# A change to a kernel

A Trainium2 kernel in raw Bass. Each change is traced through the code before it is run; then its result is given, and at the end why.

## The inputs

From the reference program:

~~~python
D_MODEL = 1024
BATCH = 1
SEQ = 512
DEPTH = 1
GRID_W = 64
CTX_LEN = 256
MIX_WIDTH = D_MODEL
FOURIER_HEAD_DIM = 64
FOURIER_WIDTH = MIX_WIDTH // 4
FOURIER_HEADS = FOURIER_WIDTH // FOURIER_HEAD_DIM
SSD_WIDTH = MIX_WIDTH - FOURIER_WIDTH
SSD_HEAD_DIM = 64
SSD_HEADS = SSD_WIDTH // SSD_HEAD_DIM
SSD_GROUPS = 4
SSD_STATE = 128
GROUP_STATE = SSD_GROUPS * SSD_STATE
CONV_WIDTH = 3
CHUNK = 128
D_FF = 2816
N_MOD = 9
MACARON_WEIGHT = 0.5
EPS = 1e-6
CONV_DIM = GROUP_STATE + SSD_WIDTH + GROUP_STATE
PROJ_WIDTH = FOURIER_WIDTH + SSD_WIDTH + CONV_DIM + 2 * SSD_HEADS
DEPTH_2 = 2
HEAD_DIM = 64
BLOCK = 128
ROPE_THETA = 10000.0
FOX_HEADS = 8
DSA_HEADS = 8
IDX_HEADS = 4
IDX_DIM = 64
DSA_TOPK_MAX = 256
RET_HEADS = 8
SWA_Q_HEADS = 8
SWA_KV_HEADS = 2
SWA_WINDOW = 128
N_BRANCH = 4
BRANCH_WIDTH = 8 * HEAD_DIM
N_IN = sum(COL_SIZES)
_drawn_inputs = setup_inputs
def setup_inputs(seed=0):
    out = dict(first_inputs(seed))
    for name, value in second_inputs(seed + 1).items():
        if name != "x":
            out[name + "_2"] = value
    return out
def setup_inputs(seed=0):
    import zlib
    import numpy as np
    out = dict(_drawn_inputs(seed))
    spreads = {}
    factors = {'conv_b': 2.938,
     'd_skip': 3.075,
     'forget_bias_2': 40.416,
     'ret_norm_2': 6.945,
     'attn_sinks_2': 97.107,
     'ffn_norm_2': 3.054,
     'conv_b_2': 5.849,
     'final_norm_2': 21.71}
    for name, (base, spread) in spreads.items():
        noise = np.random.default_rng([zlib.crc32(name.encode()), seed]).standard_normal(out[name].shape)
        drawn = base * np.exp(spread * noise) if base else spread * noise
        out[name] = jnp.asarray(drawn.astype(out[name].dtype))
    for name, factor in factors.items():
        out[name] = (out[name] * factor).astype(out[name].dtype)
    return out
~~~

## The kernel

This version passes the check below. Parts that the changes do not touch are left out, as marked.

~~~python
from contextlib import ExitStack
import numpy as np
import concourse.bass as bass
from concourse import mybir
F32 = mybir.dt.float32
F32R = mybir.dt.float32r
ALU = mybir.AluOpType
ACT = mybir.ActivationFunctionType
AX = mybir.AxisListType
D = 1024
L = 512
LC = 256
FF = 2816
NH = 12
# ... lines 15 to 17 left out
Z0, C0, XS0, B0, DT0 = 256, 1024, 1536, 2304, 2816
QA, KA, VA, FA, QB, KB, VB, QI, KI, WI, QC, KC, VC, GC, QD, KD, VD, GT = (
    0, 512, 1024, 1536, 1544, 2056, 2120, 2184, 2440, 2504, 2508, 3020, 3532, 4044, 4556, 5068, 5196, 5324)
def plan():
    s = []
    def fm(key, pieces):
        s.append((key, tuple(pieces), 0, 8, sum(p[3] for p in pieces)))
    def cols(key, name, i, at, n):
        for c in range(0, n, 128):
            fm(key, [(name, i, at + c, 128)])
    def tm(key, pieces):
        n = sum(p[3] for p in pieces)
        if 8 * n <= CAP:
            s.append((key, tuple(pieces), 0, 8, n))
        else:
            s.append((key, tuple(pieces), 0, 4, n))
            s.append((key, tuple(pieces), 4, 4, n))
    def ffn(n, g_name, g_at, u_name, u_at, d_name, i):
        for g in range(2):
            for j in range(11 * g, 11 * g + 11):
                fm(n, [(g_name, i, g_at + 128 * j, 128)])
                fm(n, [(u_name, i, u_at + 128 * j, 128)])
            for m in range(8):
                s.append((n, ((d_name, i, 128 * m, 128),), 11 * g, 6, 128))
                s.append((n, ((d_name, i, 128 * m, 128),), 11 * g + 6, 5, 128))
# ... lines 43 to 53 stand in the diff
        w2 = "w_in_2"
        def branch(n):
            if n == 0:
                cols("gt", w2, l, GT, 1024)
                after_first()
            for m in range(0, 8, 2):
                if n > 0:
                    cols("gt", w2, l, GT + 1024 * n + 128 * m, 256)
                s.append(("br", (("w_branch_2", (l, n), 128 * m, 256),), 0, 4, 256))
        def after_first():
            cols("qd", w2, l, QD, 512)
            cols("kc", w2, l, KC, 512)
            tm("vc", [(w2, l, VC, 256)])
            tm("vc", [(w2, l, VC + 256, 256)])
        cols("qi", w2, l, QI, 256)
        fm("kbi", [(w2, l, KI, 64), (w2, l, KI, 64)])
        fm("kbi", [(w2, l, KB, 64), (w2, l, KB, 64)])
        tm("vbwf", [(w2, l, VB, 64), (w2, l, WI, 4), (w2, l, FA, 8)])
# ... lines 72 to 88 left out
def offsets(stream):
    at, where, out = 0, {}, []
    for _, pieces, k0, nk, nc_ in stream:
# ... lines 92 to 110 left out
CAT = {}
_n = 0
for _k, _w in CON:
    CAT[_k] = _n
# ... lines 115 to 154 left out
class Eng:
# ... lines 156 to 162 left out
    def do(self, fn, after=(), inc=True):
        self.wait(after)
        if not inc:
            fn(self.e)
            return None
        self.n += 1
        fn(self.e).then_inc(self.sem, 1)
        return (self.sem, self.n)
    def now(self):
        return (self.sem, self.n)
# ... lines 173 to 191 left out
class Ring:
    def __init__(self, aps):
        self.slots, self.i = [Slot(a) for a in aps], 0
    def take(self):
        for _ in self.slots:
            s = self.slots[self.i % len(self.slots)]
            self.i += 1
            if not s.out:
                s.out = True
                return s
        raise AssertionError("all slots of a ring are held")
def chain(*gens):
    for g in gens:
        yield from g
def program(nc, WS, AW, XT, CT, FW, PR, CN, OUT):
    STREAM = plan()
    OFF, _ = offsets(STREAM)
    ctx = ExitStack()
    names = [0]
    def sbuf(stack, shape, dt=F32):
        names[0] += 1
        return stack.enter_context(nc.sbuf_tensor(f"b{names[0]}", shape, dt))
    with ctx:
        def sem(n):
            return ctx.enter_context(nc.semaphore(n))
        P = Eng(nc.tensor, sem("s_pe"))
        A = Eng(nc.scalar, sem("s_act"))
        V = Eng(nc.vector, sem("s_dve"))
        G = Eng(nc.gpsimd, sem("s_pool"))
        S = Eng(nc.sync, sem("s_sp"))
# ... lines 222 to 226 left out
        def pool(fn, after):
            return G.do(fn, [after, G.now()])
        def dma(eng, out, in_, after=()):
            k = didx[0] % ND
            didx[0] += 1
            eng.wait([after, (dsem[k], dcount[k])] if dcount[k] else after)
            dcount[k] += 16
            eng.e.dma_start(out, in_).then_inc(dsem[k], 16)
            return (dsem[k], dcount[k])
# ... lines 236 to 239 left out
        HH = sbuf(ctx, [128, 8, L], F32R)
        HL = sbuf(ctx, [128, 8, L], F32R)
# ... lines 242 to 249 left out
        T = Ring([sbuf(ctx, [128, 512]) for _ in range(5)])
        TB = Ring([sbuf(ctx, [128, 512]) for _ in range(5)])
        PSt = [ctx.enter_context(nc.psum_tensor(f"ps{i}", [128, 512], F32)) for i in range(8)]
        PS = Ring(PSt[0:6])
        PY = Ring(PSt[6:8])
        def pv(name, i=0, n=1):
            return par[:, PAT[name] + i:PAT[name] + i + n]
        st = {"dma": 0, "split": 0, "use": 0}
        raw_tok, raw_free, split_tok, split_free = {}, [[] for _ in range(NR)], {}, [[] for _ in range(NS)]
        def pump_dma(limit):
            while st["dma"] < min(limit, len(STREAM)):
                c = st["dma"]
                _, _, _, nk, n = STREAM[c]
                k = c % NR
                S.wait(raw_free[k])
# ... lines 265 to 268 left out
        def pump_split(limit):
            while st["split"] < min(limit, len(STREAM)):
                c = st["split"]
                _, _, _, nk, n = STREAM[c]
# ... lines 273 to 283 left out
        def next_w(key):
# ... lines 285 to 287 left out
            _, _, k0, nk, n = STREAM[c]
# ... lines 289 to 297 left out
        def barrier():
            t = [e.now() for e in (P, A, V, G) if e.n] + [(dsem[k], dcount[k]) for k in range(ND) if dcount[k]]
            for e in (P, A, V, G):
                e.wait(t)
            return t
        bg = {"gen": None, "rate": 0.0, "due": 0.0}
        def tick(us):
            gen = bg["gen"]
            if gen is None:
                return
            bg["due"] += us * bg["rate"]
            while bg["due"] >= 1.0:
                bg["due"] -= 1.0
# ... lines 311 to 322 stand in the diff
            t = None
            for k in ks:
                a = after(k)
                for n, (u, v) in enumerate(((0, 0), (0, 1), (1, 0))):
                    begin, end = first and k == ks[0] and n == 0, k == ks[-1] and n == 2
                    t = P.do(lambda e: e.matmul(ps, lhs(k)[u], rhs(k)[v], start=begin, stop=last and end),
                             [a, ps_free if begin else None], inc=end)
                if k != ks[-1]:
                    tick(3 * ps.shape[-1] / 2400.0)
            tick(3 * ps.shape[-1] / 2400.0)
            return t
        def fm_tile(key, nk, src, rdy, N):
            b, k = PS.take(), 0
            while k < nk:
                w = next_w(key)
                t = mm3(b[:, 0:N], b.free, lambda i: (w.hi[:, i - k, :], w.lo[:, i - k, :]), src,
                        list(range(k, k + w.nk)), lambda i: [w.tok, rdy[i]], k == 0, k + w.nk == nk)
# ... lines 340 to 342 left out
        def lin_fm(key, count, src, rdy, N, evac, nk=8):
            for m in range(count):
                b, t = fm_tile(key, nk, src, rdy, N)
                evac(m, b, t)
                yield
        def lin_tm(key, count, src, rdy, nb, evac):
            for c in range(count):
                banks, k = [PS.take() for _ in range(nb)], 0
                while k < 8:
                    w = next_w(key)
                    for tb in range(nb):
                        b = banks[tb]
                        t = mm3(b[:, 0:w.n], b.free,
                                lambda i: tuple(x[:, 128 * tb:128 * tb + 128] for x in src(i)),
                                lambda i: (w.hi[:, i - k, :], w.lo[:, i - k, :]), list(range(k, k + w.nk)),
                                lambda i: [w.tok, rdy[i]], k == 0, k + w.nk == 8)
                        if tb == nb - 1:
                            done_w(w, t)
                        if k + w.nk == 8:
                            evac(c, tb, b, t)
                    k += w.nk
                yield
        def split(hi, lo, x, after, scale=1.0):
            a = A.do(lambda e: e.activation(hi, x, ACT.Copy, scale=scale), after)
            v = V.do(lambda e: e.scalar_tensor_tensor(lo, x, scale, hi.bitcast(F32), ALU.mult, ALU.subtract)
                     if scale != 1.0 else e.tensor_tensor(lo, x, hi.bitcast(F32), ALU.subtract), [after, a])
            return [a, v]
# ... lines 370 to 372 left out
        class Norm:
            def __init__(self, N, n=8):
                self.b, self.N, self.n, self.i, self.held = PY.take(), N, n, 0, None
            def add(self, tile, tok):
# ... lines 377 to 380 left out
            def flush(self):
                if self.held is None:
                    return
                q, a = self.held
                self.held = None
                i = self.i
                self.i += 1
                self.p = P.do(lambda e: e.matmul(self.b[:, 0:self.N], ones, q[:, 0:self.N], start=(i == 0),
                                                 stop=(i == self.n - 1)), [a, c_tok, self.b.free if i == 0 else None])
                q.free = [self.p]
# ... lines 391 to 396 left out
        def prenorm(tiles, toks, N, gain, shift, free, out, HH, HL):
# ... lines 398 to 402 left out
            for i in range(8):
# ... lines 404 to 408 left out
                else:
                    a = A.do(lambda e: e.activation(HH[:, i, 0:N], q[:, 0:N], ACT.Identity, bias=shift(i)),
                             [v, free, m_tok])
                    v2 = V.do(lambda e: e.scalar_tensor_tensor(
# ... lines 413 to 419 left out
        def addnorm(dst, dtoks, tiles, toks, N, gain, nr, out):
            r, t = nr.finish()
            for i in range(8):
# ... lines 423 to 425 left out
                v2 = V.do(lambda e: e.tensor_tensor(dst[i], dst[i], q[:, 0:N], ALU.add), [v, dtoks[i]])
# ... lines 427 to 431 left out
        def src_of(hi, lo, N):
            return lambda k: (hi[:, k, 0:N], lo[:, k, 0:N])
        hsrc = src_of(HH, HL, L)
# ... lines 435 to 444 left out
        def ada(ring, blocks):
            pend, todo = [], [(n, kp) for n in blocks for kp in range(4)]
            def load():
                if todo:
                    n, kp = todo.pop(0)
                    s = ring.take()
                    pend.append((n, kp, s, dma(S, s[:, :], AW[4 * n + kp], s.free)))
            for _ in range(len(ring.slots)):
                load()
            while pend:
                n, kp, s, tk = pend.pop(0)
# ... lines 456 to 487 left out
        def shift(idx, which):
            return lambda i: mod[:, 8 * idx + i, which:which + 1]
        def gain(i):
            return lambda t: gn[:, i, t:t + 1]
        def parg(name, at=0):
            return lambda t: pv(name, at + t)
        def ffn(key, ph, Y, ytok, src, rdy, N, conv=None, norm=None):
            hh = sbuf(ph, [128, 11, N], F32R)
            hl = sbuf(ph, [128, 11, N], F32R)
            for g in range(2):
                hr = []
                for j in range(11):
# ... lines 500 to 510 left out
                    else:
# ... lines 512 to 521 left out
                        v1 = taps(bg, tg, q, jj)
# ... lines 523 to 525 left out
                        v2 = taps(b, t, h, jj + 22)
# ... lines 527 to 544 left out
        def softplus(x, tmp, after):
            ab, u, w, d = tmp
            v = V.do(lambda e: e.tensor_scalar(ab, x, -1.0, None, ALU.mult), after)
            v = V.do(lambda e: e.tensor_tensor(ab, ab, x, ALU.min), [v])
            a = A.do(lambda e: e.activation(u, ab, ACT.Exp), [v])
            v = V.do(lambda e: e.tensor_scalar(w, u, 1.0, None, ALU.add), [a])
            a = A.do(lambda e: e.activation(ab, w, ACT.Ln), [v])
            v = V.do(lambda e: e.tensor_scalar(d, w, -1.0, 1e-30, ALU.add, ALU.max), [v])
            v = V.do(lambda e: e.reciprocal(w, d), [v, a])
            v = V.do(lambda e: e.tensor_tensor(ab, ab, w, ALU.mult), [v, a])
            v = V.do(lambda e: e.tensor_tensor(ab, ab, u, ALU.mult), [v])
            v = V.do(lambda e: e.scalar_tensor_tensor(d, u, -0.5, u, ALU.mult, ALU.mult), [v])
            v = V.do(lambda e: e.tensor_tensor(d, d, u, ALU.add), [v])
            v = V.do(lambda e: e.tensor_tensor(d, d, ab, ALU.max), [v])
            return V.do(lambda e: e.scalar_tensor_tensor(x, x, 0.0, d, ALU.max, ALU.add), [v])
        def conv_silu(out, b, t, ch, N, after):
            w0, w1, w2 = (pv("conv_w", 14 * r + ch) for r in range(3))
            o = T.take()
            a = A.do(lambda e: e.activation(o[:, 0:N], b[:, 0:N], ACT.Identity, bias=pv("conv_b", ch), scale=w1),
                     [t, o.free])
            v = V.do(lambda e: e.scalar_tensor_tensor(o[:, 1:N], b[:, 0:N - 1], w0, o[:, 1:N], ALU.mult, ALU.add), [a])
            v = V.do(lambda e: e.scalar_tensor_tensor(o[:, 0:N - 1], b[:, 1:N], w2, o[:, 0:N - 1], ALU.mult, ALU.add),
                     [v])
            b.free = [v]
            a = A.do(lambda e: e.activation(out, o[:, 0:N], ACT.Silu), [v, after])
            o.free = [a]
            return a
        def turn(dst, src, nb, after):
            b = PS.take()
            for i in range(nb):
                p = P.do(lambda e: e.transpose(b[:, 128 * i:128 * i + 128], src[:, 128 * i:128 * i + 128], ident),
                         [after, b.free if i == 0 else None, c_tok], inc=(i == nb - 1))
            a = A.do(lambda e: e.activation(dst, b[:, 0:128 * nb].rearrange("p (i n) -> p i n", i=nb), ACT.Copy), [p])
            b.free = [a]
            return a, p
        def upto(strip, j, lo, n, ofs=0):
            at = 385 + lo - 128 * j + ofs
            return strip[:, at:at + n]
        pump_dma(NR)
        x = tiles_of(X)
        with ExitStack() as ph:
# ... lines 586 to 590 left out
            barrier()
        cstk = ExitStack()
        CX = sbuf(cstk, [128, 8, LC])
        HC = sbuf(cstk, [128, 8, LC], F32R)
        LW = sbuf(cstk, [128, 8, LC], F32R)
        dcx = dma(A, CX[:, :, :], CT.rearrange("p (t n) -> p t n", t=8))
        cx = tiles_of(CX)
        rdyc = []
        ystk = ExitStack()
        yx, ytx = sbuf(ystk, [128, 8, L]), [None] * 8
        with ExitStack() as ph:
            ring = Ring([sbuf(ph, [128, 1024]) for _ in range(2)])
            nx = Norm(L)
            def side():
                yield from prenorm(cx, [dcx] * 8, LC, gain(6), shift(0, 1), [], rdyc, HC, LW)
                yield from ada(ring, range(4, 18))
# ... lines 607 to 612 left out
            barrier()
        toks, rdy = [], []
        with ExitStack() as ph:
            yc, ytc = sbuf(ph, [128, 8, LC]), [None] * 8
            hold = {}
            def side():
                yield from addnorm(x, [d2] * 8, tiles_of(yx), ytx, L, gain(1), nx, toks)
                yield from prenorm(x, toks, L, gain(2), shift(3, 0), [P.now()], rdy, HH, HL)
                hold["n"] = Norm(LC)
            class Late:
                def add(self, tile, tok):
                    hold["n"].add(tile, tok)
            run(ffn("ffn1c", ph, yc, ytc, src_of(HC, LW, LC), rdyc, LC, norm=Late()), side(), 0.3)
            toks_c = []
            run(addnorm(cx, [dcx] * 8, tiles_of(yc), ytc, LC, gain(7), hold["n"], toks_c))
            barrier()
        ystk.close()
        mx = ExitStack()
        h0 = sbuf(mx, [128, 2, 4, 192])
        nalog = sbuf(mx, [128, 24])
        dt = sbuf(mx, [128, 4, 24])
# ... lines 634 to 646 stand in the diff
        with ExitStack() as ph:
            strips = sbuf(ph, [128, 1800])
            cdt = sbuf(ph, [128, 2, 24])
            cda = sbuf(ph, [128, 2, 24])
            wg = sbuf(ph, [128, 2, 24])
            tmp = sbuf(ph, [128, 4, 4, 24])
            xw = sbuf(ph, [128, 2, 2, 192])
# ... lines 654 to 756 stand in the diff
                a = conv_silu(o[:, 0:LC], b, t, 4 + m, LC, o.free)
                dst = xt[:, :, 128 * m:128 * m + 128] if m < 6 else bt[:, :, 128 * (m - 6):128 * (m - 6) + 128]
                a2, p = turn(dst, o, 2, a)
                o.free = [p]
                tt.append(a2)
            def csums():
                v = softplus(cdt[:, :, :], [tmp[:, i, 0:2, :] for i in range(4)], cdts)
                for i in range(2):
                    v = V.do(lambda e: e.tensor_tensor(cda[:, i, :], cdt[:, i, :], nalog[:, :], ALU.mult), [v])
                yield
                for i in range(2):
                    for d, (strip, js, o) in enumerate(((sb_, range(i, 2), 1), (sf, range(0, i + 1), -1))):
                        js = list(js)
                        b = PS.take()
                        for j in js:
                            p = P.do(lambda e: e.matmul(b[:, 0:12], upto(strip, j, 128 * i, 128, o),
                                                        cda[:, j, 12 * d:12 * d + 12],
                                                        start=(j == js[0]), stop=(j == js[-1])),
                                     [v, b.free if j == js[0] else None])
                        a = A.do(lambda e: e.activation(wg[:, i, 12 * d:12 * d + 12], b[:, 0:12], ACT.Exp), [p])
# ... lines 777 to 784 stand in the diff
                    for i in range(2):
                        for r in range(3):
                            h = 3 * g + r
                            v = V.do(lambda e: e.tensor_scalar(
                                xw[:, d, i, 64 * r:64 * r + 64], xt[:, i, 64 * h:64 * h + 64],
                                wg[:, i, 12 * d + h:12 * d + h + 1], None, ALU.mult), [sums_tok["w"], tt, pfree[d]])
                    b = PS.take()
                    for i in range(2):
                        p = P.do(lambda e: e.matmul(b[:, 0:192], bt[:, i, 128 * g:128 * g + 128], xw[:, d, i, :],
                                                    start=(i == 0), stop=(i == 1)), [v, tt, b.free if i == 0 else None])
                    pfree[d] = [p]
# ... lines 796 to 818 stand in the diff
        def group(g):
            gt_[g] = []
            for i in range(4):
                b = PS.take()
                p = P.do(lambda e: e.matmul(b[:, :], bT[:, g, 128 * i:128 * i + 128], cT[:, g, :],
                                            start=True, stop=True), [btt[g], ct[g], b.free])
                a = A.do(lambda e: e.activation(gg[:, i, :], b[:, :], ACT.Copy), [p, gfree[0]])
                b.free = [a]
                gt_[g].append(a)
        def head(h):
            g, r, hp = h // 3, h % 3, h % 2
            if hp == 0:
                ybs[h // 2] = PY.take()
            yb = ybs[h // 2]
            art = []
            for d in range(2):
                b = PS.take()
                for n, part in enumerate((arh, arl)):
                    p = P.do(lambda e: e.matmul(b[:, :], idr[0:12, h:h + 1].to_broadcast([12, 128]), part[:, d, :],
                                                start=(n == 0), stop=(n == 1)),
                             [sums_tok["row", d], i_tok, b.free if n == 0 else None], inc=n == 1)
                a = A.do(lambda e: e.activation(ar[:, hp, d, :], b[:, :], ACT.Copy), [p, arfree[hp]])
                b.free = [a]
# ... lines 842 to 848 stand in the diff
            state["art", h] = art
        def u1(h, i):
            hp, hf, hb = h % 2, h, 12 + h
            lo, hi = 128 * i, 128 * i + 128
            q, dg = TB.take(), TB.take()
            art = state["art", h]
            V.do(lambda e: e.scalar_tensor_tensor(dg[:, 0:128], ar[:, hp, 0, lo:hi], acol[:, i, hf:hf + 1], mf,
                                                  ALU.subtract, ALU.add), [art, act_, dm, dg.free])
            v = V.do(lambda e: e.scalar_tensor_tensor(dg[:, 128:256], ar[:, hp, 1, lo:hi], acol[:, i, hb:hb + 1], mb,
                                                      ALU.subtract, ALU.add))
            al = None
            if i > 0:
                al = A.do(lambda e: e.activation(q[:, 0:lo], ar[:, hp, 1, 0:lo], ACT.Exp, bias=nacol[:, i, hb:hb + 1]),
                          [art, act_, q.free])
            if i < 3:
                al = A.do(lambda e: e.activation(q[:, hi:512], ar[:, hp, 0, hi:512], ACT.Exp,
                                                 bias=nacol[:, i, hf:hf + 1]), [art, act_, q.free])
# ... lines 866 to 868 left out
        def u2(h, i):
# ... lines 870 to 872 left out
            m_ = T.take()
            v = V.do(lambda e: e.tensor_scalar(dg[:, 0:128], dg[:, 256:384], dt[:, i, hf:hf + 1], None, ALU.mult), [a])
            if i > 0:
                V.do(lambda e: e.scalar_tensor_tensor(m_[:, 0:lo], q[:, 0:lo], dt[:, i, hb:hb + 1], gg[:, i, 0:lo],
                                                      ALU.mult, ALU.mult), [al, m_.free, gt_[h // 3]])
            v = V.do(lambda e: e.scalar_tensor_tensor(dg[:, 0:128], dg[:, 384:512], dt[:, i, hb:hb + 1], dg[:, 0:128],
                                                      ALU.mult, ALU.add), [v])
            if i < 3:
                w = V.do(lambda e: e.scalar_tensor_tensor(m_[:, hi:512], q[:, hi:512], dt[:, i, hf:hf + 1],
                                                          gg[:, i, hi:512], ALU.mult, ALU.mult),
                         [al, m_.free, gt_[h // 3]])
            v = V.do(lambda e: e.tensor_tensor(dg[:, 0:128], dg[:, 0:128], gg[:, i, lo:hi], ALU.mult),
                     [v, gt_[h // 3]])
            v = V.do(lambda e: e.scalar_tensor_tensor(m_[:, lo:hi], ident, pv("dskip", h), dg[:, 0:128],
                                                      ALU.mult, ALU.add), [v, m_.free])
            q.free = dg.free = [v]
            gfree[0] = [v]
            state[h, i] = (m_, v)
        def u3(h, i):
# ... lines 892 to 922 stand in the diff
                q = TB.take()
                a = A.do(lambda e: e.activation(q[:, :], sz[:, 3 * hf_ + i, :], ACT.Square),
                         [ztoks[3 * hf_ + i], q.free])
                sq.append((q, a))
            done = []
            for o, seq in enumerate([[(0, 0, 128, 0, 128, True, False), (1, 0, 64, 0, 128, False, True)],
                                     [(0, 0, 128, 0, 64, True, False), (1, 0, 64, 0, 64, False, True),
                                      (2, 0, 128, 64, 128, True, False), (1, 64, 128, 64, 128, False, True)],
                                     [(1, 64, 128, 0, 128, True, False), (2, 0, 128, 0, 128, False, True)]]):
                b = PS.take()
# ... lines 933 to 935 left out
                done.append(p)
                q2 = T.take()
# ... lines 938 to 946 left out
        barrier()
        mx.close()
        cstk.close()
        with ExitStack() as ph:
# ... lines 951 to 961 left out
            barrier()
        with ExitStack() as ph:
# ... lines 964 to 970 left out
            barrier()
        for l in range(2):
            with ExitStack() as ph:
                cs = sbuf(ph, [128, 1024])
# ... lines 975 to 985 left out
                nFh, nFl = yh[0:8, 0, :], yl[0:8, 0, :]
                wi = sbuf(ph, [128, 4, 4])
                stat = sbuf(ph, [128, 32, 5])
                cos, sin = cs[:, 0:512], cs[:, 512:1024]
                cm, band = cmb[:, 0:512], cmb[:, 512:768]
                dc = [dma(A, cs[:, :], CN[:, CAT["cos"]:CAT["cos"] + 1024]),
                      dma(A, cmb[:, :], CN[:, CAT["cm"]:CAT["cm"] + 768]),
# ... lines 993 to 1009 stand in the diff
                        toks_[m] = A.do(lambda e: e.activation(dst[:, m, :], b[:, :], ACT.Copy), [t])
                        b.free = [toks_[m]]
                    return ev
                def keep_tm(dst, toks_, w, free=None):
                    def ev(c, tb, b, t):
                        a = A.do(lambda e: e.activation(dst[:, tb, 256 * c:256 * c + w], b[:, 0:w], ACT.Copy),
                                 [t, free])
                        b.free = [a]
                        toks_.append(a)
                    return ev
                def heads(qT, kT, vt, q_tok, k_tok, v_tok, kof, vof, mask, spans, yt, yfree, extra=None, sink=None):
                    units = [(t, j, p_) for t in range(4) for j in range(4) for p_ in range(2)]
                    state, banks = {}, {}
                    def s1(u):
                        t, j, p_ = units[u]
# ... lines 1025 to 1027 left out
                        rows = slice(64 * p_, 64 * p_ + 64)
# ... lines 1029 to 1032 left out
                        if extra is not None:
                            for k, row in enumerate((nFh, nFl)):
                                p = P.do(lambda e: e.matmul(b[:, 0:n], idr[0:8, h:h + 1].to_broadcast([8, 128]),
                                                            row[:, lo:hi], start=False, stop=(k == 1)), [extra],
                                         inc=k == 1)
# ... lines 1038 to 1071 left out
                    def s3(u):
# ... lines 1073 to 1077 left out
                        yb = banks[t]
# ... lines 1079 to 1099 left out
                def select(j):
                    n = 128 * (j + 1)
                    sc = T.take()
                    for h in range(4):
                        rows = slice(64 * (h % 2), 64 * (h % 2) + 64)
# ... lines 1105 to 1134 left out
                def retention(yt, yfree, D0, D1):
                    units = [(h, i) for h in range(8) for i in range(4)]
                    state, banks, dhs = {}, {}, {}
                    ring = Ring([D0, D1])
                    def c1(u):
# ... lines 1140 to 1144 left out
                        rows = slice(64 * (h % 2), 64 * (h % 2) + 64)
# ... lines 1146 to 1151 left out
                        s, tk = dhs[h]
# ... lines 1153 to 1158 left out
                    def c2(u):
# ... lines 1160 to 1163 left out
                        yb = banks[h // 2]
# ... lines 1165 to 1169 left out
                    def norm(t):
                        yb, p = banks[t], state["p"]
# ... lines 1172 to 1245 left out
                strip = flat_mg[:, 0:900]
                lf = flat_mg[:, 1024:1056].rearrange("p (a b) -> p a b", a=4)
                tmp = flat_mg[:, 1056:1184].rearrange("p (i a b) -> p i a b", i=4, a=4)
# ... lines 1249 to 1323 left out
                barrier()
            with ExitStack() as ph:
                Y, yt = sbuf(ph, [128, 8, L]), [None] * 8
                run(ffn("ffnb", ph, Y, yt, hsrc, rdy, L, conv=l))
                toks = [V.do(lambda e: e.tensor_tensor(x[i], x[i], Y[:, i, :], ALU.add), [yt[i], toks[i]])
# ... lines 1329 to 1332 left out
                barrier()
# ... lines 1334 to 1338 left out
        for i in range(8):
# ... lines 1340 to 1342 left out
            tk = dma(S, OUT[:, 512 * i:512 * i + 512], q[:, :], [v])
            q.free = [tk]
            ot.append(tk)
        S.wait(ot)
        assert st["use"] == len(STREAM)
def kernel(**inputs):
# ... lines 1349 to 1353 left out
    def cols(v, n):
        return v.reshape(n, 128).T
# ... lines 1356 to 1362 left out
    for (_, pieces, k0, nk, n), at in zip(stream, off):
        if at in done:
            continue
        done.add(at)
        dst = ws[at:at + 128 * nk * n].reshape(128, nk, n)
# ... lines 1368 to 1398 left out
~~~

## The check

Each version is built for the chip and then run in the instruction-level simulator with its race detector on. The run must end, and the outputs must be finite and agree with the reference within bounds. A version can fail by a data race, a semaphore race, a deadlock, NaN or inf, wrong values, a read of memory that it has not written, or a refusal by the build. The simulator fills memory that was never written with NaN and refuses most reads of bytes that still belong to an earlier tile.

## Change 1, to the kernel above

~~~diff
--- before.py
+++ after.py
@@ -43,11 +43,11 @@
     ffn("ffn1", "ffn1_w_gate", 0, "ffn1_w_up", 0, "ffn1_w_down", 0)
     ffn("ffn1c", "ffn1_w_gate", 0, "ffn1_w_up", 0, "ffn1_w_down", 0)
     tm("dt", [("w_in", 0, DT0, 24)])
-    tm("uf", [("w_in", 0, 0, 256)])
-    cols("z", "w_in", 0, Z0, 768)
+    cols("xbc", "w_in", 0, C0, 1792)
     tm("cdt", [("w_in", 0, DT0, 24)])
     cols("cxb", "w_in", 0, XS0, 1280)
-    cols("xbc", "w_in", 0, C0, 1792)
+    cols("z", "w_in", 0, Z0, 768)
+    tm("uf", [("w_in", 0, 0, 256)])
     cols("wo", "w_out", 0, 0, 1024)
     ffn("ffn2", "ffn2_w_gate", 0, "ffn2_w_up", 0, "ffn2_w_down", 0)
     for l in range(2):
@@ -311,12 +311,17 @@
                 bg["gen"] = None
                 next(gen, None)
                 bg["gen"] = gen
+        pending = []
+        def flush():
+            while pending:
+                pending.pop(0)()
         def run(fore, back=(), rate=0.0):
             back = iter(back)
             bg.update(gen=back, rate=rate, due=0.0)
             for _ in fore:
                 pass
             bg["gen"] = None
+            flush()
             for _ in back:
                 pass
         def mm3(ps, ps_free, lhs, rhs, ks, after, first=True, last=True):
@@ -634,13 +639,27 @@
         da = sbuf(mx, [128, 4, 24])
         acol = sbuf(mx, [128, 4, 24])
         nacol = sbuf(mx, [128, 4, 24])
-        arh = sbuf(mx, [12, 2, L], F32R)
-        arl = sbuf(mx, [12, 2, L], F32R)
+        arow = sbuf(mx, [12, 2, L])
         masks = sbuf(mx, [128, 256])
         sz = sbuf(mx, [128, 6, L])
-        fm = sbuf(mx, [128, 2, L])
+        dd = sbuf(mx, [128, 256])
+        fw = sbuf(mx, [128, 2, 128])
         a = A.do(lambda e: e.activation(nalog[:, :], pv("alog", 0, 24), ACT.Exp), [d0])
         na_tok = V.do(lambda e: e.tensor_scalar(nalog[:, :], nalog[:, :], -1.0, None, ALU.mult), [a])
+        cT = sbuf(mx, [128, 4, L])
+        bT = sbuf(mx, [128, 4, L])
+        xtx = sbuf(mx, [128, 4, 768])
+        ct, xtt, btt = [None] * 4, [None] * 6, [None] * 4
+        def ev_x(m, b, t):
+            if m < 4:
+                ct[m] = conv_silu(cT[:, m, :], b, t, m, L, None)
+            elif m < 10:
+                o = T.take()
+                a = conv_silu(o[:, :], b, t, m, L, o.free)
+                xtt[m - 4], p = turn(xtx[:, :, 128 * (m - 4):128 * (m - 4) + 128], o, 4, a)
+                o.free = [p]
+            else:
+                btt[m - 10] = conv_silu(bT[:, m - 10, :], b, t, m, L, None)
         dm = dma(A, masks[:, :], CN[:, CAT["mf"]:CAT["mf"] + 256])
         mf, mb = masks[:, 0:128], masks[:, 128:256]
         zt = [None] * 6
@@ -654,103 +673,53 @@
             strips_t = dma(A, strips[:, :], CN[:, CAT["sf"]:CAT["sf"] + 1800])
             ds = [strips_t]
             sf, sb_ = strips[:, 0:900], strips[:, 900:1800]
-            with ExitStack() as p2:
-                tab = sbuf(p2, [128, 4096])
-                dd = sbuf(p2, [128, 256])
-                uf = sbuf(p2, [128, 4, 256])
-                fw = sbuf(p2, [128, 2, 128])
-                pcs = sbuf(p2, [128, 2, 512])
-                arow = sbuf(p2, [12, 2, L])
-                dtab = [dma(A, tab[:, :], CN[:, CAT["cl"]:CAT["cl"] + 4096]),
-                        dma(A, dd[:, :], CN[:, CAT["dc"]:CAT["dc"] + 256])]
-                z = V.do(lambda e: e.memset(fw[:, :, :], 0.0))
-                dfw = [dma(A, fw[64 * (h % 2):64 * (h % 2) + 64, h // 2, 64 * (h % 2):64 * (h % 2) + 64], FW[h], [z])
-                       for h in range(4)]
-                def fourier():
-                    pfree = [None, None]
-                    for m in range(2):
-                        pt = []
-                        for cs in range(2):
-                            b = PS.take()
-                            for i in range(4):
-                                p = P.do(lambda e: e.matmul(
-                                    b[:, :], uf[:, i, 128 * m:128 * m + 128],
-                                    tab[:, 2048 * cs + 512 * i:2048 * cs + 512 * i + 512],
-                                    start=(i == 0), stop=(i == 3)), [ut, dtab, b.free if i == 0 else None], inc=i == 3)
-                            a = A.do(lambda e: e.activation(pcs[:, cs, :], b[:, :], ACT.Copy), [p, pfree[cs]])
-                            b.free = [a]
-                            pt.append(a)
-                            yield
+            ddd = [dma(A, dd[:, :], CN[:, CAT["dc"]:CAT["dc"] + 256])]
+            z = V.do(lambda e: e.memset(fw[:, :, :], 0.0))
+            dfw = [dma(A, fw[64 * (h % 2):64 * (h % 2) + 64, h // 2, 64 * (h % 2):64 * (h % 2) + 64], FW[h], [z])
+                   for h in range(4)]
+            def ev_dt(dst, out):
+                def ev(c, tb, b, t):
+                    v = V.do(lambda e: e.tensor_tensor(dst[:, tb, :], b[:, 0:24], pv("dtb", 0, 24), ALU.add), [t])
+                    b.free = [v]
+                    out.append(v)
+                return ev
+            def sums():
+                v = softplus(dt[:, :, :], [tmp[:, i, :, :] for i in range(4)], dts)
+                for i in range(4):
+                    v = V.do(lambda e: e.tensor_tensor(da[:, i, :], dt[:, i, :], nalog[:, :], ALU.mult),
+                             [v, na_tok])
+                sums_tok["dt"] = v
+                yield
+                for i in range(4):
+                    for d, (strip, js) in enumerate(((sf, range(0, i + 1)), (sb_, range(i, 4)))):
+                        js = list(js)
                         b = PS.take()
-                        for cs in range(2):
-                            p = P.do(lambda e: e.matmul(b[:, :], dd[:, 128 * cs:128 * cs + 128], pcs[:, cs, :],
-                                                        start=(cs == 0), stop=(cs == 1)),
-                                     [pt, b.free if cs == 0 else None])
-                            pfree[cs] = [p]
-                        q = T.take()
-                        a = A.do(lambda e: e.activation(q[:, :], b[:, :], ACT.Copy), [p, q.free])
-                        b.free = [a]
-                        yield
-                        b = PS.take()
-                        p = P.do(lambda e: e.matmul(b[:, :], fw[:, m, :], q[:, :], start=True, stop=True),
-                                 [a, dfw, b.free])
-                        q.free = [p]
-                        fmt.append(A.do(lambda e: e.activation(fm[:, m, :], b[:, :], ACT.Copy), [p]))
-                        b.free = [fmt[-1]]
-                        yield
-                def ev_dt(dst, out):
-                    def ev(c, tb, b, t):
-                        v = V.do(lambda e: e.tensor_tensor(dst[:, tb, :], b[:, 0:24], pv("dtb", 0, 24), ALU.add), [t])
-                        b.free = [v]
-                        out.append(v)
-                    return ev
-                def ev_uf(c, tb, b, t):
-                    a = A.do(lambda e: e.activation(uf[:, tb, :], b[:, 0:256], ACT.Copy), [t])
-                    b.free = [a]
-                    ut.append(a)
-                def ev_z(m, b, t):
-                    zt[m] = A.do(lambda e: e.activation(sz[:, m, :], b[:, :], ACT.Silu), [t])
-                    b.free = [zt[m]]
-                def sums():
-                    v = softplus(dt[:, :, :], [tmp[:, i, :, :] for i in range(4)], dts)
-                    for i in range(4):
-                        v = V.do(lambda e: e.tensor_tensor(da[:, i, :], dt[:, i, :], nalog[:, :], ALU.mult),
-                                 [v, na_tok])
-                    sums_tok["dt"] = v
+                        for j in js:
+                            p = P.do(lambda e: e.matmul(
+                                b[:, 0:12], upto(strip, j, 128 * i, 128), da[:, j, 12 * d:12 * d + 12],
+                                start=(j == js[0]), stop=(j == js[-1])),
+                                [v, ds, b.free if j == js[0] else None])
+                        v1 = V.do(lambda e: e.tensor_copy(acol[:, i, 12 * d:12 * d + 12], b[:, 0:12]), [p])
+                        v2 = V.do(lambda e: e.tensor_scalar(nacol[:, i, 12 * d:12 * d + 12], b[:, 0:12], -1.0, None,
+                                                            ALU.mult), [p])
+                        b.free = [v1, v2]
                     yield
-                    for i in range(4):
-                        for d, (strip, js) in enumerate(((sf, range(0, i + 1)), (sb_, range(i, 4)))):
-                            js = list(js)
-                            b = PS.take()
-                            for j in js:
-                                p = P.do(lambda e: e.matmul(
-                                    b[:, 0:12], upto(strip, j, 128 * i, 128), da[:, j, 12 * d:12 * d + 12],
-                                    start=(j == js[0]), stop=(j == js[-1])),
-                                    [v, ds, b.free if j == js[0] else None])
-                            v1 = V.do(lambda e: e.tensor_copy(acol[:, i, 12 * d:12 * d + 12], b[:, 0:12]), [p])
-                            v2 = V.do(lambda e: e.tensor_scalar(nacol[:, i, 12 * d:12 * d + 12], b[:, 0:12], -1.0, None,
-                                                                ALU.mult), [p])
-                            b.free = [v1, v2]
-                        yield
-                    sums_tok["col"] = [v1, v2]
-                    for d, strip in enumerate((sf, sb_)):
-                        b = PS.take()
-                        for j in range(4):
-                            p = P.do(lambda e: e.matmul(b[0:12, :], da[:, j, 12 * d:12 * d + 12],
-                                                        upto(strip, j, 0, 512), start=(j == 0), stop=(j == 3)),
-                                     [ds, b.free if j == 0 else None])
-                        r = V.do(lambda e: e.tensor_copy(arow[:, d, :], b[0:12, :]), [p])
-                        b.free = [r]
-                        sums_tok["row", d] = split(arh[:, d, :], arl[:, d, :], arow[:, d, :], [r])
-                        yield
-                ut, fmt, dts, sums_tok = [], [], [], {}
-                rdyc = []
-                run(chain(lin_tm("dt", 1, hsrc, rdy, 4, ev_dt(dt, dts)), lin_tm("uf", 1, hsrc, rdy, 4, ev_uf)),
-                    prenorm(cx, toks_c, LC, gain(8), shift(3, 1), [P.now()], rdyc, HC, LW), 3.0)
-                run(lin_fm("z", 6, hsrc, rdy, L, ev_z), chain(sums(), fourier()), 2.5)
-                barrier()
-            xt = sbuf(ph, [128, 2, 768])
-            bt = sbuf(ph, [128, 2, 512])
+                sums_tok["col"] = [v1, v2]
+                for d, strip in enumerate((sf, sb_)):
+                    b = PS.take()
+                    for j in range(4):
+                        p = P.do(lambda e: e.matmul(b[0:12, :], da[:, j, 12 * d:12 * d + 12],
+                                                    upto(strip, j, 0, 512), start=(j == 0), stop=(j == 3)),
+                                 [ds, b.free if j == 0 else None])
+                    r = V.do(lambda e: e.tensor_copy(arow[:, d, :], b[0:12, :]), [p])
+                    b.free = [r]
+                    rows.append(r)
+                    yield
+            dts, sums_tok, rdyc, rows = [], {}, [], []
+            run(lin_tm("dt", 1, hsrc, rdy, 4, ev_dt(dt, dts)))
+            szf = sz[:, :, :].rearrange("p a b -> p (a b)")
+            xt = szf[:, 0:1536].rearrange("p (a b) -> p a b", a=2)
+            bt = szf[:, 1536:2560].rearrange("p (a b) -> p a b", a=2)
             tt, cdts = [], []
             def ev_c(m, b, t):
                 o = T.take()
@@ -777,8 +746,12 @@
                         b.free = [a]
                         yield
                 sums_tok["w"] = V.do(lambda e: e.tensor_tensor(wg[:, :, :], wg[:, :, :], cdt[:, :, :], ALU.mult), [a])
+            def side():
+                yield from prenorm(cx, toks_c, LC, gain(8), shift(3, 1), [P.now()], rdyc, HC, LW)
+                yield from sums()
+            run(lin_fm("xbc", 14, hsrc, rdy, L, ev_x), side(), 0.5)
             run(lin_tm("cdt", 1, src_of(HC, LW, LC), rdyc, 2, ev_dt(cdt, cdts)))
-            run(lin_fm("cxb", 10, src_of(HC, LW, LC), rdyc, LC, ev_c), csums(), 1.0)
+            run(lin_fm("cxb", 10, src_of(HC, LW, LC), rdyc, LC, ev_c), csums(), 0.5)
             pfree = [None, None]
             for g in range(4):
                 for d in range(2):
@@ -796,23 +769,64 @@
                     h0t = A.do(lambda e: e.activation(h0[:, d, g, :], b[:, 0:192], ACT.Copy), [p])
                     b.free = [h0t]
             barrier()
-        cT = sbuf(mx, [128, 4, L])
-        bT = sbuf(mx, [128, 4, L])
-        xt = sbuf(mx, [128, 4, 768])
+        arh, arl = (t[0:12, :, :].rearrange("p (d a) n -> p d (a n)", d=2)[:, :, 0:L] for t in (HC, LW))
+        for d in range(2):
+            sums_tok["row", d] = split(arh[:, d, :], arl[:, d, :], arow[:, d, :], rows)
         gg = CX[:, :, :].rearrange("p (a b) n -> p a (b n)", b=2)
         ar = sbuf(mx, [128, 2, 2, L])
-        ct, xtt, btt = [None] * 4, [None] * 6, [None] * 4
-        def ev_x(m, b, t):
-            if m < 4:
-                ct[m] = conv_silu(cT[:, m, :], b, t, m, L, None)
-            elif m < 10:
-                o = T.take()
-                a = conv_silu(o[:, :], b, t, m, L, o.free)
-                xtt[m - 4], p = turn(xt[:, :, 128 * (m - 4):128 * (m - 4) + 128], o, 4, a)
-                o.free = [p]
-            else:
-                btt[m - 10] = conv_silu(bT[:, m - 10, :], b, t, m, L, None)
-        run(lin_fm("xbc", 14, hsrc, rdy, L, ev_x))
+        uf = sbuf(mx, [128, 4, 256])
+        tabs = Ring([sbuf(mx, [128, 512]) for _ in range(3)])
+        ut, rdy8 = [], [None] * 8
+        def fourier():
+            todo, held = [(m, cs, i) for m in range(2) for cs in range(2) for i in range(4)], []
+            def load():
+                if todo:
+                    _, cs, i = todo.pop(0)
+                    s, at = tabs.take(), CAT[("cl", "sl")[cs]] + 512 * i
+                    held.append((s, dma(S, s[:, :], CN[:, at:at + 512], s.free)))
+            for _ in range(3):
+                load()
+            for m in range(2):
+                pc, pt = [T.take(), T.take()], []
+                for cs in range(2):
+                    b = PS.take()
+                    for i in range(4):
+                        s, tk = held.pop(0)
+                        p = P.do(lambda e: e.matmul(b[:, :], uf[:, i, 128 * m:128 * m + 128], s[:, :],
+                                                    start=(i == 0), stop=(i == 3)),
+                                 [ut, tk, b.free if i == 0 else None])
+                        s.free = [p]
+                        load()
+                        if i < 3:
+                            tick(0.86)
+                    a = A.do(lambda e: e.activation(pc[cs][:, :], b[:, :], ACT.Copy), [p, pc[cs].free])
+                    b.free = [a]
+                    pt.append(a)
+                    tick(0.86)
+                b = PS.take()
+                for cs in range(2):
+                    p = P.do(lambda e: e.matmul(b[:, :], dd[:, 128 * cs:128 * cs + 128], pc[cs][:, :],
+                                                start=(cs == 0), stop=(cs == 1)),
+                             [pt, ddd, b.free if cs == 0 else None])
+                pc[1].free = [p]
+                q = pc[0]
+                a = A.do(lambda e: e.activation(q[:, :], b[:, :], ACT.Copy), [p])
+                b.free = [a]
+                tick(1.7)
+                b = PS.take()
+                p = P.do(lambda e: e.matmul(b[:, :], fw[:, m, :], q[:, :], start=True, stop=True), [a, dfw, b.free])
+                q.free = [p]
+                rdy8[m] = split(HH[:, m, :], HL[:, m, :], b[:, :], [p])
+                b.free = rdy8[m]
+                tick(0.86)
+                yield
+        def ev_uf(c, tb, b, t):
+            a = A.do(lambda e: e.activation(uf[:, tb, :], b[:, 0:256], ACT.Copy), [t])
+            b.free = [a]
+            ut.append(a)
+        def ev_z(m, b, t):
+            zt[m] = A.do(lambda e: e.activation(sz[:, m, :], b[:, :], ACT.Silu), [t])
+            b.free = [zt[m]]
         vd, act_ = sums_tok["dt"], sums_tok["col"]
         state, arfree, gt_, ztoks, ybs = {}, [[None, None], [None, None]], {}, [None] * 6, {}
         gfree = [None]
@@ -842,7 +856,7 @@
                 art.append(a)
                 q = T.take()
                 a = A.do(lambda e: e.activation(q[:, :], ar[:, hp, d, :], ACT.Exp), [a, q.free])
-                v = V.do(lambda e: e.tensor_tensor(q[:, :], q[:, :], cT[:, g, :], ALU.mult), [a, ct[g]])
+                v = pool(lambda e: e.tensor_tensor(q[:, :], q[:, :], cT[:, g, :], ALU.mult), [a, ct[g]])
                 p = P.do(lambda e: e.matmul(yb[64 * hp:64 * hp + 64, :], h0[:, d, g, 64 * r:64 * r + 64], q[:, :],
                                             start=(d == 0), stop=False), [v, h0t, yb.free if d == 0 else None])
                 q.free = [p]
@@ -892,31 +906,38 @@
             hp = h % 2
             yb = ybs[h // 2]
             m_, v = state.pop((h, i))
-            p = P.do(lambda e: e.matmul(yb[64 * hp:64 * hp + 64, :], xt[:, i, 64 * h:64 * h + 64], m_[:, :],
+            p = P.do(lambda e: e.matmul(yb[64 * hp:64 * hp + 64, :], xtx[:, i, 64 * h:64 * h + 64], m_[:, :],
                                         start=False, stop=(i == 3)), [v, xtt[h // 2]])
             m_.free = [p]
             if hp == 1 and i == 3:
                 t = h // 2
+                assert zt[t] is not None
                 ztoks[t] = V.do(lambda e: e.tensor_tensor(sz[:, t, :], sz[:, t, :], yb[:, :], ALU.mult), [p, zt[t]])
                 yb.free = [ztoks[t]]
         units = [(h, i) for h in range(NH) for i in range(4)]
-        group(0)
-        head(0)
-        for k in range(len(units) + 2):
-            if 0 <= k - 2 < len(units):
-                u3(*units[k - 2])
-            if 0 <= k - 1 < len(units):
-                u2(*units[k - 1])
-                h, i = units[k - 1]
-                if i == 3 and h % 3 == 2 and h < NH - 1:
-                    group(h // 3 + 1)
-            if k < len(units):
-                u1(*units[k])
-                if units[k][1] == 1 and units[k][0] + 1 < NH:
+        def ssd():
+            group(0)
+            head(0)
+            yield
+            for k in range(len(units) + 2):
+                if k < len(units):
+                    u1(*units[k])
+                    yield
+                if 0 <= k - 2:
+                    u3(*units[k - 2])
+                    yield
+                if 0 <= k - 1 < len(units):
+                    u2(*units[k - 1])
+                    yield
+                    h, i = units[k - 1]
+                    if i == 3 and h % 3 == 2 and h < NH - 1:
+                        group(h // 3 + 1)
+                        yield
+                if k < len(units) and units[k][1] == 1 and units[k][0] + 1 < NH:
                     head(units[k][0] + 1)
-        rdy = [None] * 8
-        for m in range(2):
-            rdy[m] = split(HH[:, m, :], HL[:, m, :], fm[:, m, :], [fmt, P.now()])
+                    yield
+        run(chain(lin_fm("z", 6, hsrc, rdy, L, ev_z), lin_tm("uf", 1, hsrc, rdy, 4, ev_uf), fourier()), ssd(), 2.0)
+        rdy = rdy8
         for hf_ in range(2):
             sq = []
             for i in range(3):
@@ -993,17 +1014,20 @@
                       dma(A, blk[:, :], CN[:, CAT["blk"]:CAT["blk"] + 128])]
                 def rope(dst, toks_, free=None):
                     def ev(m, b, t):
-                        q, r = T.take(), T.take()
+                        flush()
+                        q = T.take()
                         a = A.do(lambda e: e.activation(q[:, :], b[:, :], ACT.Copy), [t, q.free])
-                        b.free = [a]
                         for k in range(4):
                             o, i = 32 * k, 32 * (k ^ 1)
-                            g = pool(lambda e: e.tensor_tensor(r[o:o + 32, :], q[i:i + 32, :], sin[i:i + 32, :],
-                                                               ALU.mult), [a, r.free, dc])
-                        v = V.do(lambda e: e.tensor_tensor(q[:, :], q[:, :], cos, ALU.mult), [a, dc, g])
-                        v3 = V.do(lambda e: e.tensor_tensor(dst[:, m, :], r[:, :], q[:, :], ALU.add), [v, g, free])
-                        q.free = r.free = [v3]
-                        toks_[m] = v3
+                            v = V.do(lambda e: e.tensor_tensor(dst[o:o + 32, m, :], b[i:i + 32, :], sin[i:i + 32, :],
+                                                               ALU.mult), [t, a, dc, free])
+                        b.free = [v]
+                        g = pool(lambda e: e.tensor_tensor(q[:, :], q[:, :], cos, ALU.mult), [a, dc])
+                        def last():
+                            toks_[m] = V.do(lambda e: e.tensor_tensor(dst[:, m, :], dst[:, m, :], q[:, :], ALU.add),
+                                            [v, g])
+                            q.free = [toks_[m]]
+                        pending.append(last)
                     return ev
                 def keep(dst, toks_):
                     def ev(m, b, t):
~~~

### Trace

1. The hunks, in order.
   - `plan()`: the weight order becomes `dt`, `xbc`, `cdt`, `cxb`, `z`, `uf`, `wo`.
   - `run`: a `pending` list and `flush()`, called once the foreground ends.
   - `mx` buffers: `arh`, `arl`, `fm` go. `arow`, `dd`, `fw` move in, and `cT`, `bT`, `xtx` are allocated early, with `ev_x`.
   - Context phase: the block with `tab`, `uf`, `pcs` goes. `xt`, `bt` become views of `sz`, `xbc` runs first, and `rows` collects tokens.
   - After the barrier: `arh`, `arl` are views of `HC`, `LW`. `uf`, a three-slot ring `tabs` and a streamed `fourier` writing `HH`, `HL` appear.
   - `head`: the product with `cT` moves to `pool`.
   - `u3` reads `xtx`; `ssd()` is a background generator in the order u1, u3, u2.
   - `rope`: four PSUM products go straight into `dst`, and the final add is deferred.

2. Weight order. The calls run `lin_tm("dt")`, `lin_fm("xbc", 14)`, `lin_tm("cdt")`, `lin_fm("cxb", 10)`, then `chain(lin_fm("z", 6), lin_tm("uf", 1), fourier())`. Columns give 1792/128 = 14, 1280/128 = 10 and 768/128 = 6. Neither `side()`, `csums` nor `ssd` calls `next_w`. The order matches the plan.

3. Space, in bytes per partition. The new `mx` before the inner stack holds 6144 (`h0`) + 96 + 1536 + 4096 (`arow`) + 1024 + 12288 (`sz`) + 1024 + 1024 + 8192 + 8192 + 12288 = 55904. Adding `ar` 8192, `uf` 4096 and `tabs` 6144 gives 74336. The old peak was 33376 in `mx`, 12384 in `ph` (7200 + 576 + 1536 + 3072) and 30720 in `p2`, or 76480. The new peak is lower.

4. Can `xt`/`bt` inside `sz` meet `ev_z`? `xt` takes floats 0..1535 and `bt` 1536..2559 of 3072. Their last readers are the `xw` products and the `h0` matmuls. `barrier()` makes P, A, V and G wait for all of them, and `ev_z` writes `sz` only in the later `run`. `ev_x` writes `xtx`, not `xt`. Closed by that barrier.

5. Row sums. `rows` holds both V copies into `arow`, and `split(..., rows)` waits for them. The view of `HC` is [12, 2, 1024] cut to 512: d=0 covers blocks 0 and 1, d=1 blocks 4 and 5. `HC` and `LW` are F32R, and the last `cxb` matmul is before the barrier. `cstk` closes after `mx`. `sums_tok["row", d]` is set before `head(0)`. Both halves have a writer before their first read.

6. Background during `xbc`. `prenorm` fills `rdyc`, and `run` drains the background before `cdt`, so every entry exists. `tmp` is used by `sums` and then `csums`; each ACT result in the first softplus is awaited by a later V instruction, so the second starts on finished data.

7. Do the DMAs into `tabs` race with old readers of the closed stack? If the stack is reused in order, `ar` and `uf` fill 12288 bytes and `tabs[0]` overlaps the last 96 bytes of `xw`. `barrier()` does not make S wait, and a fresh slot has no tokens. The S queue does carry `S.wait(raw_free[k])` before each weight load. Seven or more `next_w` calls come between the barrier and `fourier`. If a weight conversion issued after the barrier frees a raw slot S waited on, the order follows, since P, A, V and G all waited. The pump bodies are left out, so this is likely rather than shown. Some risk stays.

8. `tabs` by hand. Three loads hold (0,0,0), (0,0,1), (0,0,2). The first trip pops slot 0, matmuls, sets `s.free = [p]`, and `load()` takes slot 0 for (0,0,3) waiting on p. Sixteen entries are popped in the same order. At the end `todo` is empty and `load` does nothing. Each matmul waits on its own `tk`; S waits only on issued tokens. No cycle.

9. `fourier` into `HH`. `z` and `uf` matmuls read `HH[:, 0:2]`. The split waits `[p]`, a later PE matmul; the Trainium skill's tensor-engine page states that MATMULs start and complete in program order. `split` runs V after A on the bank, and `b.free = rdy8[m]` covers both. `pc[0]` is overwritten only after the matmul that reads it.

10. Rings with `ssd` in the background. T: `fourier` holds 2, one `m_` waits between u2 and u3, and `head` takes one more, 4 of 5. TB: after u1(k) units k-1 and k hold 4 of 5, and u2(k-1) releases two before u1(k+1). PS: `uf` holds 4, a background step takes 1, 5 of 6. PY: `head(2)` takes the second slot at unit (1,1), and `head(4)` comes after u3(1,3) freed the first. All fit.

11. `assert zt[t] is not None`. One `z` tile gives 8 ticks of 0.64, times 2.0, about 10 steps. The multiply for t=0 comes at k = 9, near step 30, when `z` tiles 0 and 1 are done; t=3 comes at k = 33, beyond step 100, after all six. The assertion holds.

12. `gg` and `ar`. Group 1 follows u2(2,3) and waits `gfree[0]`, its last V token. The early u1(3,0) reads `ar` and `acol`, not `gg`. `head(h+1)` follows u1(h-1,3) by several trips, so `arfree` is set. u1, u3, u2 keeps each `m_` written before u3 pops it.

13. `pool` in `head`: `q` and `cT` are both SBUF, so the GpSimd ban on PSUM is not met. It waits on `a` and `ct[g]`, and the PE waits on its token.

14. `rope` operands. V reads `b[i:i+32]` from PSUM and `sin[i:i+32]` from SBUF; that is one PSUM input, as the PSUM page of the Trainium skill permits. For k=0, rows 32..63 go to `dst[0:32]`, for k=3 rows 64..95 go to 96..127, the old mapping. V waits on `a`, so ACT and V do not meet in the bank. `last()` waits on `v` and `g` and reads complete data.

15. Is `toks_[m]` read before `last()` runs? It stays `None` until the next rope evacuation or the end of the foreground. `flush()` comes before `for _ in back`, so later runs see it. A consumer inside the same foreground or its background would see `None` and race. Those calls are left out. One T slot is also held longer; the old form took two for a moment, the new form takes one. No printed line breaks it.

16. No certain fault was found. The riskiest new access is the deferred add in `rope`, closed for later runs by `flush()` at the end of the foreground; the S loads into `tabs` come next. The forecast is a pass, with a data race the likeliest failure.

Verdict before the run: it passes the check (chance of passing: 73 in 100).

### Result

The version passed the check.

## Why change 1 passed

A near version failed with a data race:

~~~text
PsumBankConflict: PSUM bank conflict (core 0): DVE READ(ps0) and the earlier Activation READ(ps0) both use PSUM bank 0, partitions 32-63, and nothing orders them: the earlier instruction is Activation instruction #930 and engine DVE is only synchronized with Activation instructions through #924.
Prior Instruction I-13765 : ACT Activation wait:S[s_pe]>=667 out=[dt.float32@b24_set:[[512, 128], [1, 512]]] in=[dt.float32@ps0_set:[[512, 128], [1, 512]], 0, 1, 0] func=ActivationFunctionType.Copy  update:S[s_act]++1
[cut]
~~~

From that version to this one:

~~~diff
--- before.py
+++ after.py
@@ -1021,6 +1021,6 @@
                             o, i = 32 * k, 32 * (k ^ 1)
                             v = V.do(lambda e: e.tensor_tensor(dst[o:o + 32, m, :], b[i:i + 32, :], sin[i:i + 32, :],
-                                                               ALU.mult), [t, dc, free])
-                        b.free = [a, v]
+                                                               ALU.mult), [t, a, dc, free])
+                        b.free = [v]
                         g = pool(lambda e: e.tensor_tensor(q[:, :], q[:, :], cos, ALU.mult), [a, dc])
                         def last():
~~~

The place most easily broken is the PSUM reads in `rope`. ScalarE copies `b[:, :]` into `q`, and VectorE multiplies `b[i:i + 32, :]` straight from the same bank. Both need only the matmul token `t`, so `t` alone leaves them unordered. Here the products wait on `[t, a, dc, free]`. The copy has therefore finished before the first product, and `b.free = [v]` is enough for the next user, since `v` is the last of four products on one strict FIFO queue and they all follow `a`.

The near version waited only on `[t, dc, free]`. Its message reports a DVE read and an Activation read of bank 0, partitions 32-63, with DVE synchronized only through #924 while the read is #930. The Activation instruction is a Copy, and the `k = 0` product reads `b[32:64]`. The printed part of the message shows no DVE instruction, but the two versions differ only in the `rope` wait and in `b.free`, and the version with `a` in the wait passed, so this is the `rope` pair. `b.free = [a, v]` ordered only later users of the bank.

The rule is in the message and in the Trainium skill's PSUM page: two engines on one bank and quadrant need ordering, reads against reads included. The `cos` product may stay on GpSimd because `q` and `cos` are in SBUF. `flush()` after the foreground issues the last deferred add, and so sets its token, before the remaining background and later runs.

The trace in hindsight. Step 14 decided it: "V waits on `a`, so ACT and V do not meet in the bank" is the line the near version lacked. Step 16 ranked the deferred add and the `tabs` loads as riskier, although the near run shows the bank wait as the demonstrated hazard.

Step 12 is false in "by several trips": `head(h+1)` is issued in the trip of unit (h,1), two trips after u1(h-1,3).

The byte sums of step 3 recount to 74336 against 76480, and the 96-byte overlap of step 7 holds for in-order stack reuse.

Steps 7, 12 and 15 rested partly on left-out lines: the pump bodies, the setting of `arfree`, and the `rope` consumers. The pass settles those doubts for the simulator only; a chip is not run.

To carry over. When an evacuation is changed so that a second engine reads the PSUM bank directly, check that one engine's reads wait on the other's token. A shared matmul token or a later `b.free` does not order the two.
